# A change to a kernel

A Trainium2 kernel in raw Bass. Each change is traced through the code before it is run; then its result is given, and at the end why.

## The inputs

From the reference program:

~~~python
D_MODEL = 1024
BATCH = 1
SEQ = 2048
DEPTH = 1
DEC_BATCH = 8
DEC_SEQ = 8
PAST_LEN = 16384
PAGE_SIZE = 128
MIX_WIDTH = D_MODEL
CONV_WIDTH = MIX_WIDTH // 2
CONV_GROUPS = 8
CONV_K = 3
M_WIDTH = MIX_WIDTH - CONV_WIDTH
M_HEADS = 4
HEAD_DIM = M_WIDTH // M_HEADS
N_META = 16
CHUNK = 128
EPS = 1e-6
PROJ_SPLITS = [CONV_WIDTH, CONV_WIDTH, CONV_WIDTH, CONV_WIDTH,
               M_WIDTH, M_WIDTH, M_WIDTH, M_WIDTH, M_WIDTH,
               M_HEADS, M_HEADS]
PROJ_WIDTH = sum(PROJ_SPLITS)
kernel_name = 'hymba_conv_mlstm_decode_step'
_drawn_inputs = setup_inputs
def setup_inputs(seed: int = 0) -> dict:
    key = jax.random.key(seed)
    ks = jax.random.split(key, 16)
    f32 = jnp.float32
    return {
        'x_prompt': jax.random.normal(ks[0], (BATCH, SEQ, D_MODEL), f32),
        'x_sample': jax.random.normal(ks[1], (DEC_BATCH, DEC_SEQ, D_MODEL), f32),
        'state_conv': jax.random.normal(ks[2], (DEC_BATCH, CONV_K - 1, CONV_WIDTH), f32),
        'state_mlstm_c': 0.5 * jax.random.normal(ks[3], (DEC_BATCH, M_HEADS, HEAD_DIM, HEAD_DIM), f32),
        'state_mlstm_n': 0.5 * jax.random.normal(ks[4], (DEC_BATCH, M_HEADS, HEAD_DIM), f32),
        'state_mlstm_m': jax.random.normal(ks[5], (DEC_BATCH, M_HEADS), f32),
        'meta_tokens': jax.random.normal(ks[6], (N_META, D_MODEL), f32),
        'norm_gain': 1.0 + 0.05 * jax.random.normal(ks[7], (D_MODEL,), f32),
        'w_in': jax.random.normal(ks[8], (D_MODEL, PROJ_WIDTH), f32) * D_MODEL ** -0.5,
        'conv_w': jax.random.normal(ks[9], (CONV_K, CONV_WIDTH), f32) * CONV_K ** -0.5,
        'b_igate': 0.1 * jax.random.normal(ks[10], (M_HEADS,), f32),
        'b_fgate': jnp.linspace(3.0, 6.0, M_HEADS, dtype=f32) + 0.1 * jax.random.normal(ks[11], (M_HEADS,), f32),
        'mh_norm_gain': 1.0 + 0.05 * jax.random.normal(ks[12], (M_WIDTH,), f32),
        'w_out': jax.random.normal(ks[13], (MIX_WIDTH, D_MODEL), f32) * MIX_WIDTH ** -0.5,
        'final_norm_gain': 1.0 + 0.05 * jax.random.normal(ks[14], (D_MODEL,), f32),
    }
def setup_inputs(seed=0):
    import zlib
    import numpy as np
    out = dict(_drawn_inputs(seed))
    spreads = {}
    factors = {'meta_tokens': 2.695, 'mh_norm_gain': 5.424}
    for name, (base, spread) in spreads.items():
        noise = np.random.default_rng([zlib.crc32(name.encode()), seed]).standard_normal(out[name].shape)
        drawn = base * np.exp(spread * noise) if base else spread * noise
        out[name] = __import__('jax').numpy.asarray(drawn.astype(out[name].dtype))
    for name, factor in factors.items():
        out[name] = (out[name] * factor).astype(out[name].dtype)
    return out
~~~

## The kernel

This version passes the check below. Parts that the changes do not touch are left out, as marked.

~~~python
import concourse.bass as bass
from concourse import mybir
from contextlib import ExitStack
F32 = mybir.dt.float32
F16 = mybir.dt.float16
BF16 = mybir.dt.bfloat16
ALU = mybir.AluOpType
ACT = mybir.ActivationFunctionType
P = 128
D = 1024
KT = D // P
SEQ = 2048
# ... lines 13 to 18 left out
BT = CH * P
# ... lines 20 to 22 left out
WS = 64.0
SK = float(P) ** -0.5
K, V, Q, GC, HC, GB, ZC, O, ZM = range(9)
NT = 9
TILE_COL = {GB: 0, GC: CW, HC: 2 * CW, ZC: 3 * CW, Q: 4 * CW, K: 5 * CW, V: 6 * CW, O: 7 * CW, ZM: 8 * CW}
# ... lines 28 to 35 left out
XBUF = 3
SEGS = [(0, META)] + [(META + DS * i, DS) for i in range(DB)]
SAMPLE_ROUNDS = [(0, 3), (3, 6), (6, 8)]
UNITS = SEQ // (2 * P)
# ... lines 40 to 46 stand in the diff
X_END = {V: (0,), Q: (1,), GC: (2,), HC: (4,), GB: (6,)}
X_SQUARE = {K: 0, Q: 1, GC: 2, HC: 3}
SPLIT_AT_HALF = {Q: (4,), GC: (5,), HC: (6,), GB: (7,), ZC: (8,)}
DVE_TURN = 72
ACT_TURN = 37
def t0_uses(b, first):
    names = []
    for t in range(NT):
        names += [("mix", t)] if b == 0 else []
        names += {V: [] if first and b == 0 else ["hT"], Q: ["kT"]}.get(t, [])
        names += [("x", r) for r in X_HALF.get(t, ()) + X_END.get(t, ())] if first else []
    return names
def t1_uses(b, first):
    names = []
    for t in range(NT):
        names += {K: ["mix cols"] if b == 0 else [], Q: ["cols"]}.get(t, []) if first else []
        names += {Q: ["args"], GC: ["kv"], HC: ["score"], GB: ["num"], O: ["hT"]}.get(t, []) if b == 0 else []
        names += [("state", t - V)] if b == 1 and t in (V, Q, GC) else []
        names += {ZC: ["gates"], ZM: ["next cols"] if b == NB - 2 else []}.get(t, []) if first else []
# ... lines 66 to 81 left out
def nth(g, b):
    return g * NB + b
class Order:
    def __init__(self, eng, sem, per_turn):
        self.eng, self.sem, self.per_turn, self.n, self.base, self.last = eng, sem, per_turn, 0, 0, None
    def did(self, instruction):
        instruction.then_inc(self.sem, 1)
        self.n += 1
        self.last = (self.sem, self.base + self.n)
    def mark(self, instruction, sem, value):
        self.last = (sem, value)
# ... lines 93 to 103 left out
    def leave(self, turns):
        assert self.n - self.start == self.per_turn, (self.sem, self.n - self.start, self.per_turn)
        self.base, self.last = (turns - 1) * self.per_turn, None
def build(nc, x_prompt, x_sample, state_conv, state_c, state_n, state_m, meta, norm_gain, w_in, conv_w,
# ... lines 108 to 110 left out
    with ctx:
# ... lines 112 to 114 left out
        def sem(name):
            return ctx.enter_context(nc.semaphore(name))
# ... lines 117 to 126 left out
        xs = [sb(f"xs{i}", [P, D]) for i in range(XBUF)]
        junk = sb("junk", [P, D], F16)
        xtmp = [sb(f"xtmp{i}", [P, BT]) for i in range(2)]
        fgain = sb("fgain", [P, D])
# ... lines 131 to 174 left out
        qm = sb("qm", [P, DB * (MIX + DS)])
        cs = sb("cs", [P, DB, DV1])
        selm, dselm = sb("selm", [MIX, 2]), sb("dselm", [P, DB])
# ... lines 178 to 184 stand in the diff
        Z = [(xs[0][:, :], xs[1][:, :]), (xs[2][:, :], flat[1])]
        p1s = [x[:, :] for x in xtmp]
        def w_pair(w, t):
            return w[:, t:t + 2, :, :].rearrange("p a k c -> p (a k c)")[:, 0:YOPS * 2 * P]
        cs16 = cs[:, :, :].rearrange("p b v -> p (b v)").bitcast(F16)
        yops = [[w_pair(Wh, Q), w_pair(Wl, Q), w_pair(Wh, HC), w_pair(Wl, HC)],
                [w_pair(Wh, ZC), w_pair(Wl, ZC), flat[2].bitcast(F16)[:, 0:YOPS * 2 * P], cs16[:, 0:YOPS * 2 * P]]]
# ... lines 192 to 196 left out
        par_in, states_in, bias_in, gate_in, fg_in, cs_in = (sem(n) for n in (
            "par_in", "states_in", "bias_in", "gate_in", "fg_in", "cs_in"))
        x_in = [sem(f"x_in{i}") for i in range(XBUF)]
        w_in_s = [sem(f"w_in{i}") for i in range(STAGES)]
        const, rows_const, const2, bias_clear = (sem(n) for n in ("const", "rows_const", "const2", "bias_clear"))
        w_high, w_low, g_high, g_low = sem("w_high"), sem("w_low"), sem("g_high"), sem("g_low")
        x_sq, x_ms, x_rs, x_scaled = sem("x_sq"), sem("x_ms"), sem("x_rs"), sem("x_scaled")
        x_high, x_low = sem("x_high"), sem("x_low")
        tile_done, p_free = sem("tile_done"), [sem("p0_free"), sem("p1_free")]
        t0_full, t0_free, t1_full, t1_free = sem("t0_full"), sem("t0_free"), sem("t1_full"), sem("t1_free")
        a_full, a_free, s_full, s_free = sem("a_full"), sem("a_free"), sem("s_full"), sem("s_free")
        e_full, e_ready, n_full, n_free = sem("e_full"), sem("e_ready"), sem("n_full"), sem("n_free")
        g_logits, g_abs, g_exp, g_ln, rows_ready = (
            sem(n) for n in ("g_logits", "g_abs", "g_exp", "g_ln", "rows_ready"))
        sel_ready, q_scaled, gc_used = sem("sel_ready"), sem("q_scaled"), sem("gc_used")
        tanh_zc, tanh_zm, g_done = sem("tanh_zc"), sem("tanh_zm"), sem("g_done")
        rec_ready, h_sq, h_ms, h_rs = sem("rec_ready"), sem("h_sq"), sem("h_ms"), sem("h_rs")
        yc_ready, yc_high, yc_low, ym_high, ym_low = (
            sem(n) for n in ("yc_ready", "yc_high", "yc_low", "ym_high", "ym_low"))
        y_out_c, y_out_m = sem("y_out_c"), sem("y_out_m")
        mx_q, mx_tanh_zc, mx_tanh_zm, mx_gc_used, mx_g = (
            sem(n) for n in ("mx_q", "mx_tanh_zc", "mx_tanh_zm", "mx_gc_used", "mx_g"))
        mx_rec, mx_sq, mx_ms, mx_rs, mx_yc, mx_yc_high, mx_yc_low, mx_ym_high, mx_ym_low = (
            sem(n) for n in ("mx_rec", "mx_sq", "mx_ms", "mx_rs", "mx_yc", "mx_yc_high", "mx_yc_low",
                             "mx_ym_high", "mx_ym_low"))
        mx_out_c, mx_out_m, mx_v_wide, mx_n, mx_states, cs_out = (
            sem(n) for n in ("mx_out_c", "mx_out_m", "mx_v_wide", "mx_n", "mx_states", "cs_out"))
        cn_meta, cn_out, dve_step, act_step, pool_step, out_sem = (
            sem(n) for n in ("cn_meta", "cn_out", "dve_step", "act_step", "pool_step", "out_sem"))
        wo_sums, wo_high, wo_low, finals, rows_out = (
            sem(n) for n in ("wo_sums", "wo_high", "wo_low", "finals", "rows_out"))
        y_sums, y_sums_high, y_sums_low, y_out_s = (
            sem(n) for n in ("y_sums", "y_sums_high", "y_sums_low", "y_out_s"))
        y_in, r_in, b_store = ([sem(f"{n}{i}") for i in range(2)] for n in ("y_in", "r_in", "b_store"))
        smp_y_in, smp_r_in, smp_full, smp_added, smp_store = (
# ... lines 232 to 238 stand in the diff
            return ap[:, META:MIX].rearrange("p (b t) -> p b t", t=DS)
        def wide(ap, n):
            return ap.unsqueeze(2).broadcast_to([ap.shape[0], ap.shape[1], n])
        def evacuations(g, b, t):
            j = NT * b + t
            return j % 2, g * (NT * NB // 2) + j // 2
# ... lines 245 to 252 left out
        def w_raw(slab):
            return flat[slab % STAGES].rearrange("p (h n c) -> p h n c", h=2, n=2)
        def slab_loads(slab):
            return 16 * (NT * H // STAGES) + 32 * (slab // STAGES + 1)
# ... lines 257 to 261 left out
        def p4_done(n):
            return products(n) + (6 if n < UNITS - 1 else 5)
# ... lines 264 to 279 left out
        def _(sp):
            def load_x(unit):
                s = unit % XBUF
                if unit >= XBUF:
                    sp.wait_ge(t0_full, t0_after_x(unit - XBUF))
                if unit == 0:
                    sp.dma_start(xs[0][0:META, :], meta).then_inc(x_in[0], 16)
                    sp.dma_start(xs[0][META:MIX, :], x_sample.rearrange("b t d -> (b t) d")).then_inc(x_in[0], 16)
                else:
                    r = (unit - 1) * P
                    sp.dma_start(xs[s][:, :], x_prompt[0, r:r + P, :]).then_inc(x_in[s], 16)
# ... lines 291 to 306 left out
            for t in range(STAGES, NT):
                sp.wait_ge(w_low, t - STAGES + 1)
# ... lines 309 to 313 left out
            for slab in range(8):
                i, q = slab // 2, slab % 2
                if slab < STAGES:
                    sp.wait_ge(w_low, NT * H - STAGES + slab + 1)
                else:
                    sp.wait_ge(wo_low, slab - STAGES + 1)
                for h in range(2):
                    rows_ = slice((i + 4 * h) * P, (i + 4 * h + 1) * P)
                    sp.dma_start(w_raw(slab)[:, h, :, :],
                                 w_out[rows_, :].rearrange("p (n c) -> p n c", n=2)[:, :, q * 2 * P:(q + 1) * 2 * P]
                                 ).then_inc(w_in_s[slab % STAGES], 16)
            sp.dma_start(fgain[:, :], final_gain.rearrange("(o d) -> o d", o=1).broadcast_to([P, D])).then_inc(fg_in, 16)
            sp.wait_ge(mx_out_c, 16 * H)
            sp.wait_ge(mx_out_m, 16 * H)
            for k in range(KT):
                sp.dma_start(ysmp[:, k, :].rearrange("p (s t) -> p s t", s=2), y_mid[k, :, :, META:MIX]).then_inc(smp_y_in, 16)
            def load_y(u):
                done = NB * (H - 1) + u // 2 + 1
                sp.wait_ge(y_out_c, 16 * done)
                sp.wait_ge(y_out_m, 16 * done)
                sp.wait_ge(y_out_s, 16 * done)
                for g in range(H):
                    sp.dma_start(yops[u % 2][g], y_ops[u, g, :, :]).then_inc(y_in[u % 2], 16)
# ... lines 337 to 349 stand in the diff
            load_y(1)
            for u in range(2, UNITS):
                sp.wait_ge(prod_done, p3_done(u - 2))
# ... lines 353 to 358 stand in the diff
            def step(ins):
                ins.then_inc(pool_step, 1)
                made[0] += 1
# ... lines 362 to 370 left out
            def x_power(unit):
# ... lines 372 to 375 left out
                pool.tensor_tensor(rsx[0:n, unit:unit + 1], msx[0:n, unit:unit + 1], halves[0:n, 0:1], ALU.pow).then_inc(x_rs, 1)
# ... lines 377 to 410 left out
            def store_y(g, b, part):
                done, out = ((yc_low, y_out_c), (ym_low, y_out_m))[part]
                pool.wait_ge(done, nth(g, b) + 1)
# ... lines 414 to 419 left out
            def store_sums(g, b):
                pool.wait_ge(y_sums_low, nth(g, b) + 1)
                dst = y_ops[2 * b:2 * b + 2, bass.ds(g, 1), :, S1 * 2 * P:].rearrange("r g p e -> p (r g) e")
# ... lines 423 to 433 stand in the diff
                pool.wait_ge(done, g + 1)
                dst = y_mid[bass.ds(g + H * part, 1), :, :, 0:MIX].rearrange("k p s t -> p (k s) t")
                pool.dma_start(dst, ystm[:, part, :, :]).then_inc(out, 16)
            def pool_block(g, b, first, following=None):
                if first:
                    x_power(1 + CH * (b + 1))
                if not (first and b == 0):
                    store_y(g if b else g - 1, b - 1 if b else NB - 1, 1)
                if first:
                    for c in range(1, CH):
                        x_power(1 + CH * (b + 1) + c)
                if following == "output weights":
                    for slab in range(5):
                        output_sums(slab)
                if not (first and b == 0):
                    store_sums(g if b else g - 1, b - 1 if b else NB - 1)
                if b == 0:
                    pool.wait_ge(mx_ms, g + 1)
                    pool.tensor_tensor(hm[:, 4:5], hm[:, 3:4], halves[0:MIX, 0:1], ALU.pow).then_inc(mx_rs, 1)
# ... lines 453 to 457 left out
                if following == "output weights":
                    for slab in range(5, 7):
                        output_sums(slab)
                store_y(g, b, 0)
                if following == "output weights":
                    output_sums(7)
                pool.wait_ge(h_ms, nth(g, b) + 1)
# ... lines 465 to 467 left out
                if b == NB - 1:
                    pool.wait_ge(s_free, nth(g, b) * 3 + 3)
# ... lines 470 to 476 left out
            pool_block(H - 1, NB - 1, False, "output weights")
            store_y(H - 1, NB - 1, 1)
            store_sums(H - 1, NB - 1)
            def residuals(n):
                pool.wait_ge(r_in[n % 2], 32 * (n // 2 + 1))
                pool.wait_ge(p1_copied, n + 1)
                z1, z2 = Z[n % 2]
                for part in (z1[:, BT:D], z2[:, BT:D], z2[:, 0:BT]):
                    pool.tensor_tensor(part, part, p1s[n % 2], ALU.add).then_inc(x_plus, 1)
            def b_power(tile, n):
                pool.wait_ge(b_ms, tile + 1)
                pool.tensor_tensor(rsx[0:n, tile:tile + 1], msx[0:n, tile:tile + 1], halves[0:n, 0:1], ALU.pow).then_inc(b_rs, 1)
# ... lines 489 to 495 stand in the diff
            pool.wait_ge(finals, 1)
            pool.dma_start(m_p.rearrange("o h -> h o"), mst[:, NB * CH + 1:NB * CH + 2]).then_inc(out_sem, 16)
            pool.dma_start(m_s.rearrange("b h -> h b"), smn[:, :]).then_inc(out_sem, 16)
            b_power(0, DB * DS)
            pool.wait_ge(b_out, 1)
            pool.dma_start(y_sample.rearrange("b t d -> (b t) d"), zsmp[0:DB * DS, :]).then_inc(smp_store, 16)
            residuals(0)
            for n in range(UNITS):
                if n < UNITS - 1:
                    residuals(n + 1)
                store_unit(n)
                if n == 0:
                    pool.wait_ge(rows_out, 1)
                    at = 0
                    for dst in (n_s.rearrange("b h p -> (b h) p"), conv_s.rearrange("b j (h p) -> (b j h) p", p=P), n_p[0],
                                conv_p[0].rearrange("j (h p) -> (j h) p", p=P)):
                        pool.dma_start(dst, prow[at:at + dst.shape[0], :]).then_inc(out_sem, 16)
# ... lines 513 to 519 stand in the diff
        @block.tensor
        def _(pe):
            mm = nc.tensor.matmul
# ... lines 523 to 529 left out
            def value_product(out, tok, n):
                for k in range(KT):
                    xh, xl = xTh[:, k, tok:tok + n], xTl[:, k, tok:tok + n]
                    mm(out, xh, Wh[:, V, k, :], start=(k == 0), stop=False)
                    mm(out, xh, Wl[:, V, k, :], start=False, stop=False)
                    last = mm(out, xl, Wh[:, V, k, :], start=False, stop=(k == KT - 1))
# ... lines 536 to 540 left out
            def x_round(unit, r, count):
                n = MIX if unit == 0 else P
                pe.wait_ge(x_scaled, unit + 1)
# ... lines 544 to 654 left out
            def mixed_end(g, b, t, first):
# ... lines 656 to 660 left out
                if t == GC:
                    pe.wait_ge(t0_free, t0(g, b, ("mix", V), first) + 1)
                    use_t1(t1(g, b, "kv", first))
                    nc.tensor.transpose(T1[0:MIX, 0:P], kfm[:, :], ident[:, :]).then_inc(t1_full, 1)
                if t == HC:
                    pe.wait_ge(t0_free, t0(g, b, ("mix", Q), first) + 1)
# ... lines 667 to 786 left out
        def _(act):
            order = Order(act, act_step, ACT_TURN)
            did, mark, fn = order.did, order.mark, order.after(nc.scalar.activation)
# ... lines 790 to 813 left out
            def columns_part(first_chunk, chunks_, n, count):
# ... lines 815 to 828 left out
                mark(fn(out, T1[:, 256:256 + k * H].rearrange("p (c h) -> p c h", h=H), ACT.Exp).then_inc(t1_free, 1), t1_free, count + 1)
            def split_w(g, t):
                act.wait_ge(w_in_s[t % STAGES], g * (16 * NT // STAGES) + 16 * (t // STAGES + 1))
                mark(fn(Wh[:, t, :, :], wst[t % STAGES][:, :, :], ACT.Copy, scale=WS).then_inc(w_high, 1), w_high, g * NT + (t + 1))
            def copy(out, src, scale):
                return fn(out, src, ACT.Copy, scale=scale)
            def mixed_start(g, b, t, first):
# ... lines 836 to 851 left out
                if t == ZC:
                    act.wait_ge(mx_g, g)
                    mark(fn(tzm[:, :], src, ACT.Tanh, scale=0.5 / WS).then_inc(mx_tanh_zc, 1), mx_tanh_zc, g + 1)
                if t == O:
                    mark(fn(tom[:, :], src, ACT.Tanh, scale=0.5 / WS).then_inc(t0_free, 1), t0_free, count + 1)
                if t == ZM:
                    mark(fn(tzm[:, :], src, ACT.Tanh, scale=0.5 / WS).then_inc(mx_tanh_zm, 1), mx_tanh_zm, g + 1)
            def heads_high(g, b, count):
# ... lines 860 to 862 left out
                mark(fn(yst[:, 1, :, 0, :], chunks(dp[:, :]), ACT.Copy).then_inc(ym_high, 1), ym_high, n)
            def sums_high(g, b):
# ... lines 865 to 867 left out
                mark(fn(ysumst[:, :, :, 0, :].rearrange("p r o t -> p (r o) t"), ysum[:, :, :, :].rearrange("p r o t -> p (r o) t"),
                        ACT.Copy).then_inc(y_sums_high, 1), y_sums_high, n)
            def at_half(g, b, t, first):
# ... lines 871 to 877 left out
                if t == GC and b == 0:
                    act.wait_ge(t1_full, t1(g, b, "args", first) + 1)
                    did(fn(dpm[:, :], T1[0:MIX, 0:MIX], ACT.Exp))
                    mark(fn(ehm[:, :], T1[:, P:P + MIX], ACT.Exp).then_inc(t1_free, 1), t1_free, t1(g, b, "args", first) + 1)
# ... lines 882 to 890 left out
            def evacuate(g, b, t):
# ... lines 892 to 896 left out
                act.wait_ge(tile_done, n * NT + (t + 1))
# ... lines 898 to 907 left out
                if t == ZC:
                    act.wait_ge(g_done, n)
                    mark(fn(tz[:, :], src, ACT.Tanh, scale=0.5 / WS).then_inc(tanh_zc, 1), tanh_zc, n + 1)
                if t == O:
                    mark(fn(to[:, :], src, ACT.Tanh, scale=0.5 / WS).then_inc(free, 1), free, left + 1)
                if t == ZM:
                    act.wait_ge(yc_ready, n + 1)
                    mark(fn(tz[:, :], src, ACT.Tanh, scale=0.5 / WS).then_inc(tanh_zm, 1), tanh_zm, n + 1)
            def at_end(g, b, t, first):
# ... lines 917 to 929 left out
                if t == GB and b == 0:
                    act.wait_ge(mx_rec, g + 1)
                    mark(fn(junk[0:MIX, 0:P], T1[0:MIX, 0:P], ACT.Square, scale=hm[:, 1:2], accum_out=hm[:, 2:3]).then_inc(mx_sq, 1), mx_sq, g + 1)
                if t == ZC:
                    act.wait_ge(yc_ready, n + 1)
                    act.wait_ge(y_out_c, n * 16)
                    mark(fn(yst[:, 0, :, 0, :], chunks(yc[:, :]), ACT.Copy).then_inc(yc_high, 1), yc_high, n + 1)
                    if b == 0:
                        act.wait_ge(mx_yc, g + 1)
                        act.wait_ge(mx_out_c, g * 16)
                        mark(fn(ystm[:, 0, 0, :], ycm[:, :], ACT.Copy).then_inc(mx_yc_high, 1), mx_yc_high, g + 1)
                if t == O:
                    act.wait_ge(rec_ready, n + 1)
                    for c in range(CH):
                        last = fn(junk[:, 0:P], N[c // 2][:, (c % 2) * DV1:(c % 2) * DV1 + P], ACT.Square,
                                  scale=rec[:, c:c + 1], accum_out=hss[:, c:c + 1])
# ... lines 946 to 948 left out
                if first and t in X_SQUARE and (b or t != K):
                    x_scale(1 + CH * (b + 1) + X_SQUARE[t])
                if t == ZM and b == 0:
                    act.wait_ge(t1_free, t1(g, b, "hT", first) + 1)
                    act.wait_ge(mx_out_m, g * 16)
                    mark(fn(ystm[:, 1, 0, :], ymm[:, :], ACT.Copy).then_inc(mx_ym_high, 1), mx_ym_high, g + 1)
                if first:
                    if t == ZC:
# ... lines 957 to 960 left out
            def x_end(b, t, first):
                for r in X_END.get(t, ()) if first else ():
                    x_high_part(1 + CH * (b + 1) + r // 2, r % 2, t0(0, b, ("x", r), first))
                if first and b == 0 and t == V:
                    split_w(0, STAGES)
            def output_high(slab):
                i, q = slab // 2, slab % 2
                raw, sums = w_raw(slab), (w_sums(xTh, i, 0, q), w_sums(xTh, i, 1, q))
                act.wait_ge(w_in_s[slab % STAGES], slab_loads(slab))
# ... lines 970 to 977 stand in the diff
                    load_w(act, g + 1, 0)
                    load_w(act, g + 1, 1)
                    act.wait_ge(cs_out, (g + 1) * 16)
                    load_states(act, g + 1)
                for t in range(NT):
# ... lines 983 to 985 left out
                    if t in (HC, GB):
                        x_end(b, t, first)
                    evacuate(g, b, t)
                    if t not in (HC, GB):
                        x_end(b, t, first)
                    at_end(g, b, t, first)
                    if following == "weights":
                        act.wait_ge(tile_done, nth(g, b) * NT + (t + 1))
                        split_w(g + 1, t)
                        if t < NT - 2:
# ... lines 996 to 1005 stand in the diff
            x_square(0)
            x_square(1)
            act.wait_ge(bias_clear, 1)
# ... lines 1009 to 1013 left out
            did(fn(Wg[:, :, 0:H], wgst[:, :, H:2 * H], ACT.Copy, scale=WS))
            mark(fn(Wg[:, :, 32:GR], wgst[:, :, 0:H], ACT.Copy, scale=WS).then_inc(g_high, 1), g_high, 1)
# ... lines 1016 to 1040 left out
            with act.Fori(1, H) as g:
                order.enter(g)
                act_block(g - 1, NB - 1, False, "weights")
# ... lines 1044 to 1046 left out
            act_block(H - 1, NB - 1, False, "output weights")
            heads_high(H, 0, t0(H, 0, "hT", False) - t0_uses(0, False).index("hT"))
            sums_high(H, 0)
            def b_square(tile, z, n):
                mark(fn(junk[0:n, :], z, ACT.Square, accum_out=ssx[0:n, tile:tile + 1]).then_inc(b_sq, 1), b_sq, tile + 1)
            def p1_copy(n):
                act.wait_ge(prod_done, products(n - 1) + P1_NEXT_DONE if n else 1)
# ... lines 1054 to 1062 stand in the diff
                act.wait_ge(c22_out, n + 1)
                act.wait_ge(c21_out, n + 1)
                b_square(1 + 2 * n, Z[n % 2][1], P)
                act.wait_ge(c11_out, n + 1)
                act.wait_ge(c12_out, n + 1)
                b_square(2 + 2 * n, Z[n % 2][0], P)
        @block.vector
        def _(dve):
            order = Order(dve, dve_step, DVE_TURN)
            did, mark = order.did, order.mark
            tt, ts, stt, scan, copy, reciprocal, memset = (order.after(op) for op in (
# ... lines 1074 to 1077 left out
            def x_scale(unit):
                n, s = (MIX if unit == 0 else P), unit % XBUF
                dve.wait_ge(x_rs, unit + 1)
                mark(ts(xs[s][0:n, :], xs[s][0:n, :], rsx[0:n, unit:unit + 1], None, ALU.mult).then_inc(x_scaled, 1), x_scaled, unit + 1)
            def x_low_part(i):
# ... lines 1083 to 1085 left out
                mark(tt(xTl[:, 4 * r:4 * r + 4, tok:tok + n], xtmp[i % 2][:, 0:4 * n].rearrange("p (k t) -> p k t", k=4),
                   xTh[:, 4 * r:4 * r + 4, tok:tok + n], ALU.subtract).then_inc(x_low, 1), x_low, i + 1)
# ... lines 1088 to 1092 left out
            def gate_abs(unit, n):
                dve.wait_ge(g_logits, unit + 1)
                count = GATE_COUNTS[unit]
                mark(stt(grow[:, 0:n], T1[64:64 + GR, 0:n], 1.0 / WS, grow[:, 0:n], ALU.mult, ALU.add).then_inc(t1_free, 1), t1_free, count + 1)
                f, t = grow[0:H, 0:n], gt[:, 0:n]
                mark(stt(t, f, -1.0, f, ALU.mult, ALU.min).then_inc(g_abs, 1), g_abs, unit + 1)
# ... lines 1099 to 1153 left out
            def split_w(g, t):
                dve.wait_ge(w_high, g * NT + (t + 1))
                mark(stt(Wl[:, t, :, :], wst[t % STAGES][:, :, :], WS, Wh[:, t, :, :], ALU.mult, ALU.subtract).then_inc(w_low, 1), w_low, g * NT + (t + 1))
# ... lines 1157 to 1164 left out
            def mixed_start(g, b, t, first):
# ... lines 1166 to 1170 left out
                if t == HC:
                    dve.wait_ge(t0_full, at + 1)
                    dve.wait_ge(t0_free, t0(g, b, ("mix", GC), first) + 1)
# ... lines 1174 to 1176 left out
                    mark(stt(useg[:, :, 2:], samples(src), 1 / WS, samples(gcm), ALU.mult, ALU.mult).then_inc(t0_free, 1), t0_free, at + 1)
                    dve.wait_ge(t0_free, at + 1)
                    mark(pick(states, useg[:, :, DS:DS + 2]).then_inc(mx_gc_used, 1), mx_gc_used, g + 1)
                if t == GB:
                    dve.wait_ge(t0_full, at + 1)
                    mark(stt(ycm[:, :], src, 1 / WS, ycm[:, :], ALU.mult, ALU.mult).then_inc(t0_free, 1), t0_free, at + 1)
                if t == ZC:
                    dve.wait_ge(mx_tanh_zc, g + 1)
                    mark(stt(zsm[:, :], tzm[:, :], 1.0, src, ALU.add, ALU.mult).then_inc(t0_free, 1), t0_free, at + 1)
                    dve.wait_ge(t0_free, at + 1)
                    mark(stt(ycm[:, :], ycm[:, :], 0.5 / WS, zsm[:, :], ALU.mult, ALU.mult).then_inc(mx_yc, 1), mx_yc, g + 1)
                if t == ZM:
                    dve.wait_ge(t0_free, t0(g, b, ("mix", O), first) + 1)
                    did(ts(tom[:, :], tom[:, :], 1.0, mhg[:, bass.ds(g, 1)], ALU.add, ALU.mult))
                    dve.wait_ge(mx_tanh_zm, g + 1)
                    mark(stt(zsm[:, :], tzm[:, :], 1.0, src, ALU.add, ALU.mult).then_inc(t0_free, 1), t0_free, at + 1)
                    dve.wait_ge(t0_free, at + 1)
                    mark(stt(Gm[:, :], tom[:, :], 0.25 / WS, zsm[:, :], ALU.mult, ALU.mult).then_inc(mx_g, 1), mx_g, g + 1)
# ... lines 1195 to 1197 left out
            def heads_out(g, b, at):
# ... lines 1199 to 1212 left out
                mark(tt(yst[:, 1, :, 1, :], chunks(dp[:, :]), yst[:, 1, :, 0, :], ALU.subtract).then_inc(ym_low, 1), ym_low, n)
            def sums_low(g, b):
                n = nth(g, b)
                dve.wait_ge(y_sums_high, n)
                mark(tt(ysumst[:, :, :, 1, :].rearrange("p r o t -> p (r o) t"), ysum[:, :, :, :].rearrange("p r o t -> p (r o) t"),
                        ysumst[:, :, :, 0, :].rearrange("p r o t -> p (r o) t"), ALU.subtract).then_inc(y_sums_low, 1), y_sums_low, n)
# ... lines 1219 to 1255 left out
            def evacuate(g, b, t):
# ... lines 1257 to 1259 left out
                if t == HC:
                    if b:
                        did(copy(u[:, 0:2], u[:, BT:BT + 2]))
                    dve.wait_ge(tile_done, n * NT + (t + 1))
                    j, before = evacuations(g, b, GC)
                    dve.wait_ge(p_free[j], before + 1)
                    mark(stt(u[:, 2:], src, 1 / WS, gcs[:, :], ALU.mult, ALU.mult).then_inc(free, 1), free, left + 1)
# ... lines 1267 to 1273 left out
                if t == GB:
                    dve.wait_ge(tile_done, n * NT + (t + 1))
                    mark(stt(yc[:, :], src, 1 / WS, yc[:, :], ALU.mult, ALU.mult).then_inc(free, 1), free, left + 1)
                if t == ZC:
# ... lines 1278 to 1280 left out
                    mark(stt(zs[:, :], tz[:, :], 1.0, src, ALU.add, ALU.mult).then_inc(free, 1), free, left + 1)
                    dve.wait_ge(free, left + 1)
                    mark(stt(yc[:, :], yc[:, :], 0.5 / WS, zs[:, :], ALU.mult, ALU.mult).then_inc(yc_ready, 1), yc_ready, n + 1)
                if t == ZM:
# ... lines 1285 to 1288 left out
                    mark(stt(zs[:, :], tz[:, :], 1.0, src, ALU.add, ALU.mult).then_inc(free, 1), free, left + 1)
                    dve.wait_ge(free, left + 1)
                    mark(stt(G[:, :], to[:, :], 0.25 / WS, zs[:, :], ALU.mult, ALU.mult).then_inc(g_done, 1), g_done, n + 1)
            def select(g, b, first):
# ... lines 1293 to 1297 left out
                dve.wait_ge(tile_done, n * NT + 1)
# ... lines 1299 to 1311 left out
            def at_end(g, b, t, first):
# ... lines 1313 to 1324 left out
                if t == ZC:
# ... lines 1326 to 1328 left out
                    mark(tt(yst[:, 0, :, 1, :], chunks(yc[:, :]), yst[:, 0, :, 0, :], ALU.subtract).then_inc(yc_low, 1), yc_low, n + 1)
# ... lines 1330 to 1375 left out
            def mixed_end(g, b, t, first):
# ... lines 1377 to 1384 left out
                if t == O:
                    dve.wait_ge(t0_free, t0(g, b, ("mix", V), first) + 1)
                    mark(tt(v1x[:, :, :], v1m[:, :].unsqueeze(1).broadcast_to([MIX, DB, DV1]), wide(segind[:, :], DV1), ALU.mult)
                         .then_inc(mx_v_wide, 1), mx_v_wide, g + 1)
                if t == GB:
# ... lines 1390 to 1394 left out
                    did(stt(hm[:, 0:1], hm[:, 0:1], -1.0, hm[:, 0:1], ALU.mult, ALU.max))
# ... lines 1396 to 1402 left out
                if t == ZC:
                    dve.wait_ge(mx_yc_high, g + 1)
                    mark(tt(ystm[:, 0, 1, :], ycm[:, :], ystm[:, 0, 0, :], ALU.subtract).then_inc(mx_yc_low, 1), mx_yc_low, g + 1)
                if t == ZM:
                    dve.wait_ge(mx_ym_high, g + 1)
                    mark(tt(ystm[:, 1, 1, :], ymm[:, :], ystm[:, 1, 0, :], ALU.subtract).then_inc(mx_ym_low, 1), mx_ym_low, g + 1)
            def output_low(slab):
                i, q = slab // 2, slab % 2
                dve.wait_ge(wo_high, slab + 1)
                raw, high, low = w_raw(slab), (w_sums(xTh, i, 0, q), w_sums(xTh, i, 1, q)), (w_sums(xTl, i, 0, q), w_sums(xTl, i, 1, q))
# ... lines 1413 to 1420 stand in the diff
                        mixed_start(g, b, t, first)
                    at_half(g, b, t, first)
                    if first:
                        for r in X_END.get(t, ()):
                            x_gain(1 + CH * (b + 1) + r // 2, r % 2, t0(g, b, ("x", r), first))
                        if b == 0 and t == V:
                            split_w(0, STAGES)
                    if b == 0 and t == HC:
                        mixed_conv(g)
                    evacuate(g, b, t)
                    if first:
                        for r in X_END.get(t, ()):
                            x_low_part(2 * (1 + CH * (b + 1)) + r)
                    at_end(g, b, t, first)
# ... lines 1435 to 1442 stand in the diff
            dve.wait_ge(const, 1)
            x_scale(0)
            dve.wait_ge(t1_full, 1)
# ... lines 1446 to 1452 left out
            did(stt(Wg[:, :, 64:64 + H], wgst[:, :, H:2 * H], WS, Wg[:, :, 0:H], ALU.mult, ALU.subtract))
            mark(stt(Wg[:, :, 96:96 + H], wgst[:, :, 0:H], WS, Wg[:, :, 32:GR], ALU.mult, ALU.subtract).then_inc(g_low, 1), g_low, 1)
# ... lines 1455 to 1504 left out
            def b_mean(tile, n):
                dve.wait_ge(b_sq, tile + 1)
                mark(ts(msx[0:n, tile:tile + 1], ssx[0:n, tile:tile + 1], 1.0 / D, EPS, ALU.mult, ALU.add).then_inc(b_ms, 1), b_ms, tile + 1)
            def b_final(tile, z, n):
                dve.wait_ge(b_rs, tile + 1)
                mark(stt(z, z, rsx[0:n, tile:tile + 1], fgain[0:n, :], ALU.mult, ALU.mult).then_inc(b_out, 1), b_out, tile + 1)
            def add_bank(z, bank_, done, value):
                mark(stt(z, bank_, 1 / WS, z, ALU.mult, ALU.add).then_inc(done, 1), done, value)
# ... lines 1513 to 1523 left out
            for n in range(UNITS):
# ... lines 1525 to 1529 left out
                if n:
                    b_mean(2 * n, P)
                    b_final(2 * n - 1, Z[1 - n % 2][1], P)
                dve.wait_ge(prod_done, products(n) + P2_DONE)
                add_bank(z1[:, 0:BT], one[:, :], c11_out, n + 1)
                if n:
                    b_final(2 * n, Z[1 - n % 2][0], P)
# ... lines 1537 to 1547 left out
                if n == 0:
                    dve.wait_ge(t1_full, T1_END + 1)
                    mark(copy(prow[0:STATES_OUT, :], T1[0:STATES_OUT, 0:P]).then_inc(rows_out, 1), rows_out, 1)
# ... lines 1551 to 1557 stand in the diff
         (DB, 2, CW), (DB, H, P, P), (DB, H, P), (DB, H)]
def kernel(**inputs):
    import numpy as _np
# ... lines 1561 to 1575 left out
~~~

## The check

Each version is built for the chip and then run in the instruction-level simulator with its race detector on. The run must end, and the outputs must be finite and agree with the reference within bounds. A version can fail by a data race, a semaphore race, a deadlock, NaN or inf, wrong values, a read of memory that it has not written, or a refusal by the build. The simulator fills memory that was never written with NaN and refuses most reads of bytes that still belong to an earlier tile. The race detector takes semaphore waits and drains, with what follows from them, as order. Queue order serves between TensorE's matmuls and transposes, except in the row-tile case below; on another engine it does not order a compute instruction's write after an earlier compute instruction's read, whatever the distance. It also counts as data races, when nothing orders them, two engines on one PSUM bank and 32-partition quadrant, reads included; two matmuls from different row tiles of one tiling mode into one bank and quadrant; and two Pool instructions in which different Q7 cores both read or both write the same 16 partitions, the cores being counted from each operand's start partition. A wait on an engine's compute instruction covers its earlier compute instructions. Most reads of SBUF or PSUM bytes last written under another tensor's name are refused, padding included.

## Change 1, to the kernel above

~~~diff
--- before.py
+++ after.py
@@ -40,7 +40,8 @@
 A11, A12, A22, S1, S2, S3, S4 = range(7)
 YOPS = 7
 B_T1, B_T2, B_T3, B_T4, B_21, B_22, B_11 = range(7)
-SLABS = {V: (0, 1), Q: (2,), GC: (3,), HC: (4,), GB: (5,), ZC: (6,), O: (7,)}
+SLAB_HIGH = {K: 0, V: 1, Q: 2, GC: 3, HC: 4, GB: 5, ZC: 6, O: 7}
+SLAB_LOW = {t + 1: slab for t, slab in SLAB_HIGH.items() if t < O}
 T0_PRO = 2 + 2 * CH
 T1_PRO = 4
 X_HALF = {HC: (3,), GB: (5,), ZC: (7,)}
@@ -178,7 +179,7 @@
         hm = sb("hm", [MIX, 6])
         ystm = sb("ystm", [P, 2, 2, MIX], F16)
         ssx, msx, rsx = sb("ssx", [P, 17]), sb("msx", [P, 17]), sb("rsx", [P, 17])
-        wtmp = xs[2][:, :].rearrange("p (o c) -> p o c", o=4)
+        wtmp = [xs[2 - i][:, :].rearrange("p (o c) -> p o c", o=4) for i in range(2)]
         w11 = [w[:, 0:2, :, :].rearrange("p a k c -> p (a k c)") for w in (Wh, Wl)]
         ysmp = xtmp[0][:, :].bitcast(F16).rearrange("p (k t) -> p k t", k=KT)
         zsmp = flat[0]
@@ -232,7 +233,7 @@
             sem(n) for n in ("smp_y_in", "smp_r_in", "smp_full", "smp_added", "smp_store"))
         prod_done, p1_copied, x_plus, s6_out, u7_out, c11_out, c12_out, c21_out, c22_out = (
             sem(n) for n in ("prod_done", "p1_copied", "x_plus", "s6_out", "u7_out", "c11_out", "c12_out", "c21_out", "c22_out"))
-        b_sq, b_ms, b_rs, b_out = (sem(n) for n in ("b_sq", "b_ms", "b_rs", "b_out"))
+        b_sq, b_ms, b_rs, b_out, b_last = (sem(n) for n in ("b_sq", "b_ms", "b_rs", "b_out", "b_last"))
         useg = um[:, META + 2:].rearrange("p (b t) -> p b t", t=DS + 2)
         qdiag = qm[:, :].rearrange("p (b t) -> p b t", t=MIX + DS)[:, :, META:META + DS]
         def samples(ap):
@@ -337,13 +338,12 @@
             def load_r(u):
                 for m in range(2):
                     sp.dma_start(Z[u % 2][m], x_prompt[0, (2 * u + m) * P:(2 * u + m + 1) * P, :]).then_inc(r_in[u % 2], 16)
-            sp.wait_ge(x_scaled, 17)
-            load_r(0)
             sp.wait_ge(tile_done, NT * (NB * H - 1) + GB + 1)
             load_y(0)
             sp.wait_ge(wo_low, 7)
             sp.dma_start(zsmp[0:DB * DS, :], x_sample.rearrange("b t d -> (b t) d")).then_inc(smp_r_in, 16)
             sp.wait_ge(wo_low, 8)
+            load_r(0)
             load_r(1)
             sp.wait_ge(cs_out, 16 * H)
             sp.wait_ge(tile_done, NT * NB * H)
@@ -353,6 +353,13 @@
                 load_y(u)
                 sp.wait_ge(b_store[u % 2], 32 * (u // 2))
                 load_r(u)
+            r0 = 2 * (UNITS - 1) * P
+            sp.wait_ge(b_out, 2 * UNITS)
+            sp.dma_start(y_prompt[0, r0 + P:r0 + 2 * P, :], Z[1][1]).then_inc(b_last, 16)
+            for h in range(2):
+                sp.wait_ge(b_out, 2 * UNITS + 1 + h)
+                half = slice(h * BT, (h + 1) * BT)
+                sp.dma_start(y_prompt[0, r0:r0 + P, half], Z[1][0][:, half]).then_inc(b_last, 16)
         @block.gpsimd
         def _(pool):
             made = [0]
@@ -423,11 +430,12 @@
                 pool.dma_start(dst, ysumst[:, :, :, :, :].rearrange("p r o s t -> p r (o s t)")).then_inc(y_out_s, 16)
             def output_sums(slab):
                 pool.wait_ge(w_in_s[slab % STAGES], slab_loads(slab))
-                pool.wait_ge(wo_low, slab)
-                raw = w_raw(slab)
+                if slab > 1:
+                    pool.wait_ge(wo_low, slab - 1)
+                raw, sums = w_raw(slab), wtmp[slab % 2]
                 b11, b12, b21, b22 = raw[:, 0, 0, :], raw[:, 0, 1, :], raw[:, 1, 0, :], raw[:, 1, 1, :]
-                for op, x, y in ((B_T1, b12, b11), (B_T2, b22, wtmp[:, B_T1, :]), (B_T3, b22, b12), (B_T4, b21, wtmp[:, B_T2, :])):
-                    pool.tensor_tensor(wtmp[:, op, :], x, y, ALU.subtract).then_inc(wo_sums, 1)
+                for op, x, y in ((B_T1, b12, b11), (B_T2, b22, sums[:, B_T1, :]), (B_T3, b22, b12), (B_T4, b21, sums[:, B_T2, :])):
+                    pool.tensor_tensor(sums[:, op, :], x, y, ALU.subtract).then_inc(wo_sums, 1)
                     pool.wait_ge(wo_sums, 4 * slab + op + 1)
             def store_mixed(g, part):
                 done, out = ((mx_yc_low, mx_out_c), (mx_ym_low, mx_out_m))[part]
@@ -489,7 +497,7 @@
             def store_unit(n):
                 for m in (1, 0):
                     b_power(1 + 2 * n + 1 - m, P)
-                for m in (1, 0):
+                for m in (1, 0) if n < UNITS - 1 else ():
                     pool.wait_ge(b_out, 1 + 2 * n + 1 - m + 1)
                     r0 = (2 * n + m) * P
                     pool.dma_start(y_prompt[0, r0:r0 + P, :], Z[n % 2][m]).then_inc(b_store[n % 2], 16)
@@ -513,7 +521,8 @@
                         at += dst.shape[0]
             pool.wait_ge(smp_store, 16)
             pool.wait_ge(b_store[0], 32 * UNITS // 2)
-            pool.wait_ge(b_store[1], 32 * UNITS // 2)
+            pool.wait_ge(b_store[1], 32 * (UNITS // 2 - 1))
+            pool.wait_ge(b_last, 16 * 3)
             pool.wait_ge(out_sem, 16 * 6)
             pool.wait_ge(cs_out, 16 * H)
             pool.wait_ge(cn_out, 16 * H)
@@ -970,8 +979,8 @@
                 did(fn(w11[0][:, i * BT + q * 2 * P:i * BT + (q + 1) * 2 * P], raw[:, 0, 0, :], ACT.Copy, scale=WS))
                 did(fn(sums[1][:, 1:3, :], raw[:, 1, :, :], ACT.Copy, scale=WS))
                 act.wait_ge(wo_sums, 4 * slab + 4)
-                did(fn(sums[0], wtmp[:, 0:3, :], ACT.Copy, scale=WS))
-                mark(fn(sums[1][:, 0, :], wtmp[:, 3, :], ACT.Copy, scale=WS).then_inc(wo_high, 1), wo_high, slab + 1)
+                did(fn(sums[0], wtmp[slab % 2][:, 0:3, :], ACT.Copy, scale=WS))
+                mark(fn(sums[1][:, 0, :], wtmp[slab % 2][:, 3, :], ACT.Copy, scale=WS).then_inc(wo_high, 1), wo_high, slab + 1)
             def act_block(g, b, first, following):
                 if following == "weights":
                     act.wait_ge(w_low, (g + 1) * NT - 1)
@@ -996,10 +1005,10 @@
                             act.wait_ge(w_low, (g + 1) * NT + t)
                             load_w(act, g + 1, t + 2)
                     if following == "output weights":
-                        for slab in SLABS.get(t, ()):
-                            if slab == 0:
-                                act.wait_ge(tile_done, nth(g, b) * NT + (t + 1))
-                            output_high(slab)
+                        if t in (K, HC):
+                            act.wait_ge(tile_done, nth(g, b) * NT + (K if t == K else V) + 1)
+                        if t in SLAB_HIGH:
+                            output_high(SLAB_HIGH[t])
             load_rows(act, par_in, STATES_IN, norm_gain.rearrange("(k p) -> k p", p=P), mh_gain.rearrange("(h p) -> h p", p=P),
                       conv_w.rearrange("j (h p) -> (j h) p", p=P))
             act.dma_start(wgst[:, :, :], w_in[:, IG_COL:IG_COL + 2 * H].rearrange("(k p) c -> p k c", p=P)).then_inc(gate_in, 16)
@@ -1054,9 +1063,9 @@
                 if n > 1:
                     act.wait_ge(x_plus, 3 * (n - 1))
                 mark(fn(p1s[n % 2], CHAINS[n % 2][0][:, :], ACT.Copy, scale=1 / WS).then_inc(p1_copied, 1), p1_copied, n + 1)
+            p1_copy(0)
             act.wait_ge(smp_added, 4)
             b_square(0, zsmp[0:DB * DS, :], DB * DS)
-            p1_copy(0)
             for n in range(UNITS):
                 if n < UNITS - 1:
                     p1_copy(n + 1)
@@ -1413,8 +1422,8 @@
                 part = slice(i * BT + q * 2 * P, i * BT + (q + 1) * 2 * P)
                 did(stt(w11[1][:, part], raw[:, 0, 0, :], WS, w11[0][:, part], ALU.mult, ALU.subtract))
                 did(stt(low[1][:, 1:3, :], raw[:, 1, :, :], WS, high[1][:, 1:3, :], ALU.mult, ALU.subtract))
-                did(stt(low[0], wtmp[:, 0:3, :], WS, high[0], ALU.mult, ALU.subtract))
-                mark(stt(low[1][:, 0, :], wtmp[:, 3, :], WS, high[1][:, 0, :], ALU.mult, ALU.subtract).then_inc(wo_low, 1), wo_low, slab + 1)
+                did(stt(low[0], wtmp[slab % 2][:, 0:3, :], WS, high[0], ALU.mult, ALU.subtract))
+                mark(stt(low[1][:, 0, :], wtmp[slab % 2][:, 3, :], WS, high[1][:, 0, :], ALU.mult, ALU.subtract).then_inc(wo_low, 1), wo_low, slab + 1)
             def dve_block(g, b, first, following):
                 for t in range(NT):
                     if b == 0:
@@ -1435,8 +1444,10 @@
                     if following == "weights":
                         split_w(g + 1, t)
                     if following == "output weights":
-                        for slab in SLABS.get(t, ()):
-                            output_low(slab)
+                        if t in SLAB_LOW:
+                            output_low(SLAB_LOW[t])
+                        if t == O:
+                            output_low(SLAB_HIGH[O])
             GATE_COUNTS = [1, 3] + [t1(0, b, "gates", True) for b in range(NB - 1)]
             COLS_COUNTS = ([t1(0, 0, "mix cols", True)] + [t1(0, b, "cols", True) for b in range(NB - 1)] +
                            [t1(0, NB - 2, "next cols", True)])
@@ -1551,7 +1562,11 @@
             n = UNITS - 1
             b_final(2 * n + 1, Z[n % 2][1], P)
             b_mean(2 * n + 2, P)
-            b_final(2 * n + 2, Z[n % 2][0], P)
+            dve.wait_ge(b_rs, 2 * UNITS + 1)
+            for h in range(2):
+                half = slice(h * BT, (h + 1) * BT)
+                z = Z[n % 2][0][:, half]
+                mark(stt(z, z, rsx[:, 2 * UNITS:2 * UNITS + 1], fgain[:, half], ALU.mult, ALU.mult).then_inc(b_out, 1), b_out, 2 * UNITS + 1 + h)
 _INS = ['x_prompt', 'x_sample', 'state_conv', 'state_mlstm_c', 'state_mlstm_n', 'state_mlstm_m', 'meta_tokens',
         'norm_gain', 'w_in', 'conv_w', 'b_igate', 'b_fgate', 'mh_norm_gain', 'w_out', 'final_norm_gain']
 _OUTS = [(1, SEQ, D), (DB, DS, D), (1, 2, CW), (1, H, P, P), (1, H, P), (1, H),
~~~

### Trace

1. Hunks in order.
 - `SLABS` becomes `SLAB_HIGH` (K:0, V:1, Q:2, GC:3, HC:4, GB:5, ZC:6, O:7) and `SLAB_LOW` (V:0, Q:1, GC:2, HC:3, GB:4, ZC:5, O:6).
 - `wtmp` becomes two buffers, `xs[2]` and `xs[1]`.
 - Semaphore `b_last` is new.
 - SP: the wait on `x_scaled` 17 goes, and `load_r(0)` moves behind `wo_low` 8. Three stores of the last unit are added at the end.
 - Pool: `output_sums` waits for `wo_low` slab-1 when slab > 1. `store_unit` of the last unit no longer stores. The end waits change.
 - ScalarE: `output_high` reads `wtmp[slab % 2]`, the slab schedule moves, and `p1_copy(0)` precedes the sample square.
 - VectorE: `output_low` reads `wtmp[slab % 2]`, runs one tile later than the high part, and slab 7 joins slab 6 at O. The last `b_final` is split in halves.

2. Two `wtmp` buffers. Slab 0 uses `xs[2]`, slab 1 `xs[1]`, slab 2 `xs[2]` again. Is slab 2's write ordered after slab 0's last read? Pool waits `wo_low >= 1`, which is slab 0's final `stt`. Its predecessors on VectorE are covered, and ScalarE's reads come before through `wo_high`. Slab 4 waits for 3 and slab 7 for 6, which is slab 5's low part. The distances are right.

3. `xs[1]` used to be overwritten by `load_r(0)`. Its DMA now follows `wo_low` 8, after every slab. Pool's first write of `xs[1]` (slab 1) must also follow the x uses of unit 16. Pool waits for `slab_loads(1)`; SP issued that load after `w_low >= NT * H - STAGES + 2`, a VectorE count in the last head's weight split, long after the x work of g = 0. The removed `x_scaled` wait is implied. This closes.

4. The weights that `w11` overwrites. `w11[0]` covers tiles K and V; KT = 8 and P = 128 give 1024 columns each. With BT = 512 (as `z1[:, BT:D]` and D - BT imply), slab 3 ends at 512 + 256 + 256 = 1024, so slabs 0 to 3 lie in K and slabs 4 to 7 in V. ScalarE waits `tile_done` for K at t = K and for V at t = HC, just before slab 4. VectorE follows through `wo_high`. This closes as far as the printed lines go; `w_sums` is left out.

5. Progress of the slabs in block n = nth(H-1, NB-1). ScalarE at t = K now ends with `output_high(0)`, which holds `act.wait_ge(wo_sums, 4 * slab + 4)`, that is `wo_sums >= 4`. Before, slab 0 was met at the end of t = V. What must Pool pass first to give those four increments? `pool_block(H - 1, NB - 1, False, "output weights")` skips the x powers. Its first act is `store_y(g if b else g - 1, b - 1 if b else NB - 1, 1)`, so store_y(H-1, NB-2, 1). That runs `pool.wait_ge(done, nth(g, b) + 1)` on `ym_low`, with value nth(H-1, NB-2) + 1 = n. Only afterwards comes `for slab in range(5): output_sums(slab)`.

6. Who brings `ym_low` to n? VectorE's `heads_out` ends `ym_low, 1), ym_low, n)`, subtracting `yst[:, 1, :, 0, :]`, the high part. ScalarE's `heads_high` writes that with `ym_high, n)`. The tail call `heads_high(H, 0, ...)` after `act_block(H - 1, NB - 1, ...)` shows the numbering: `heads_high(g, b)` serves the preceding block, and is otherwise called inside block (g, b). So `ym_high = n` comes from ScalarE inside this same last block. Is it at t = K, before the new wait, or later?

7. The call site on ScalarE is left out (`at_half`, lines 871 to 877, or its neighbours). Printed evidence: `t0_uses` lists `V: [] if first and b == 0 else ["hT"]`, so the head transposes enter T0 during tile V. At b = 0 they come after ("mix", V). VectorE's line `dve.wait_ge(t0_free, t0(g, b, ("mix", V), first) + 1)` before it reads `v1m` resembles its waits on mix GC and mix O; mix O is printed as a ScalarE evacuation. That suggests mix V is evacuated by ScalarE in `mixed_start` at t = V. If so, a `heads_high` at t = K would wait for a T0 use queued behind ScalarE's own later evacuation at b = 0. The call then belongs to t = V or later. The old placement of slabs 0 and 1 at the end of V agrees.

8. With that placement the cycle is: ScalarE at the end of K waits `wo_sums >= 4`; Pool waits `ym_low >= n` ahead of slab 0; VectorE's `heads_out` waits for the high part; ScalarE makes the high part only in t = V, behind its blocked K. No link has another supplier: `wo_sums` is incremented only in Pool's `output_sums`, and `wo_sums` starts this block at 0. Earlier blocks have no such wait, so the stop comes in the last block. If `heads_high` did sit at K, the cycle would vanish.

9. The other waits moved together: slab 4's Pool wait `wo_low >= 3` is met by VectorE at GC, and slab 7's `wo_low >= 6` at ZC, the same tiles as the older counts 4 and 7. Only slab 0's move to K, and slab 1's partial advance, meets an unmoved Pool wait.

10. End of the kernel. UNITS = 8. Tile 15's final gives `b_out` 16, and the halves give 17 and 18. SP waits 16, 17, 18 and stores disjoint parts; `b_last` reaches 48. Odd units 1, 3, 5 give `b_store[1]` 96 = 32 * 3. The split `stt` takes `rsx` after `b_rs >= 17`, with legal [P, 1] and fp32 operands. This closes.

11. `p1_copy(0)` before `smp_added`. It writes `xtmp[0]`, which `ysmp` views and TensorE reads for the sample rows. Its wait is `prod_done >= 1`. If the sample products precede that increment on TensorE, whose matmuls the Trainium skill (TensorE page) says complete in program order, it is ordered. TensorE's lines are left out, so this stays open and is met later than step 8 anyway.

12. Ranking: the wait cycle of step 8 is met first and, given `heads_high` at t >= V, stops every schedule. The `xtmp[0]` reuse is only possible and lies behind it. The two-buffer counts and last stores hold. The forecast is a hang in the last block, with the unseen call site as the remaining doubt.

Verdict before the run: it deadlocks (chance of passing: 23 in 100).

### Result

The version deadlocked.

~~~text
DeadlockException: Deadlock detected!
simulate(): machine quiescent with 40 timeline(s) still parked — deadlock:
  core 0 I-112: parked on SemWait { wait: SyncWait { sync_type: semaphore, id: 191, ant_name: Some("wo_low"), wait_mode: sem_ge_imm, wait_value: Some(1), wait_reg: None }, receive_overhead_ns: 0 }
  core 0 I-4409: parked on SemWait { wait: SyncWait { sync_type: semaphore, id: 127, ant_name: Some("p0_free"), wait_mode: sem_ge_imm, wait_value: Some(69), wait_reg: None }, receive_overhead_ns: 29 }
~~~

## Trying a fix

Step 8 found this cycle. I-112 at `wo_low` 1 is SP's slab 3 load, awaiting slab 0; `p0_free` 69 counts the last block's V evacuation, likely awaited by TensorE for GC. Only two of 40 parked lines are printed. Slab 0's sums must precede Pool's `ym_low` wait.

~~~diff
--- before.py
+++ after.py
@@ -444,4 +444,6 @@
                 pool.dma_start(dst, ystm[:, part, :, :]).then_inc(out, 16)
             def pool_block(g, b, first, following=None):
+                if following == "output weights":
+                    output_sums(0)
                 if first:
                     x_power(1 + CH * (b + 1))
@@ -452,5 +454,5 @@
                         x_power(1 + CH * (b + 1) + c)
                 if following == "output weights":
-                    for slab in range(5):
+                    for slab in range(1, 5):
                         output_sums(slab)
                 if not (first and b == 0):
~~~

Slab 0's sums then need only its loaded weights, so ScalarE leaves K and can supply `ym_high` in V. Slab 1 follows `ym_low` as slab 0 once did, and the `wo_sums` counts keep their order. Later slabs wait on tiles already passed. The risks are left-out Pool waits and the `xtmp[0]` reuse by `p1_copy(0)`, which the hang hid; its order rests on unseen TensorE lines. Chance of passing: 77 in 100.

The patched version passed the check.

The run confirms that slab 0's sums ahead of `store_y` end the hang; the patched version was not run on a chip. The patch cures the fault and keeps slab 0 at K; Pool now issues that store behind slab 0's sums. "must precede" holds only with slab 0 at K: returning its high part to V would also do, but undoes that move. "slab 3 load" rests on the left-out value of `STAGES`.

## Why change 1 failed

The rule comes from the code: a queue blocked on a wait cannot issue the instruction that would satisfy it. Before the change ScalarE met slab 0's `wo_sums` wait at the end of V, behind the high part that Pool's `ym_low` wait needs, so the two waits formed no cycle. A chip would hang too: the Trainium skill's hang page names an unsatisfiable set of waits.

The trace in hindsight. The forecast was right, by the real cause. Step 8 decided it, on steps 5 and 6. Step 7 rested on the left-out `heads_high` call site and a guess that ScalarE evacuates mix V. The patched version changes only slab 0's place in Pool's queue and passes, which bears out that the high part comes after K; who evacuates mix V stays unseen. Step 9 is false in "slab 1's partial advance": slab 1's high part was at V under `SLABS` and stays at V under `SLAB_HIGH`, while its low part moves later, from V to Q. Step 4 left `w_sums` open, and step 11 left open `p1_copy(0)` over `xtmp[0]`. The patched version keeps both and passed, so the simulator found no fault in them.

To carry over. When a change moves a wait earlier in one engine's queue, list the waits its producer must pass before making the increments, and check that none needs an instruction queued behind the moved wait.
